# A change to a kernel

A Trainium2 kernel in raw Bass. Each change is traced through the code before it is run; then its result is given, and at the end why.

## The inputs

From the reference program:

~~~python
D_MODEL = 1024
BATCH = 1
SEQ = 256
DEPTH = 1
HEAD_DIM = 64
N_HEADS_DIL = 8
N_HEADS_MOBA = 8
N_HEADS_SELF = N_HEADS_DIL + N_HEADS_MOBA
DIL_WIDTH = N_HEADS_DIL * HEAD_DIM
MOBA_WIDTH = N_HEADS_MOBA * HEAD_DIM
MIX_WIDTH = DIL_WIDTH + MOBA_WIDTH
DILATION_PAIRS = ((128, 1), (512, 4), (2048, 16))
MOBA_BLOCK = 256
MOBA_TOPK = 3
MOBA_QCHUNK = 16
N_BUCKETS = 32
MAX_DISTANCE = 2048
N_MEM = 256
N_HEADS_MEM = 4
HEAD_DIM_MEM = D_MODEL // N_HEADS_MEM
D_FF = 2816
CONV_WIDTH = 3
EPS = 1e-6
NEG_INF = -1e30
DEPTH_2 = 2
GRID_W = 64
CTX_LEN = 256
GLA_HEADS = 4
GLA_DK = 64
GLA_DV = 128
GLA_QK = GLA_HEADS * GLA_DK
GLA_V = GLA_HEADS * GLA_DV
GLA_RANK = 16
GLA_TAU = 16.0
GLA_CHUNK = 64
MLA_HEADS = 4
MLA_D_NOPE = 128
MLA_D_ROPE = 64
MLA_D_V = 128
MLA_D_CQ = 384
MLA_D_CKV = 128
MLA_SCALE = (MLA_D_NOPE + MLA_D_ROPE) ** -0.5
NA_HEADS = 16
NA_HEAD_DIM = 64
NA_KH = 8
NA_KW = 16
ROPE_BASE = 10000.0
Q_BLOCK = 128
N_EVEN = (DEPTH_2 + 1) // 2
N_ODD = DEPTH_2 // 2
def setup_inputs(seed=0):
    out = dict(first_inputs(seed))
    for name, value in second_inputs(seed + 1).items():
        if name != "x":
            out[name + "_2"] = value
    return out
def setup_inputs(seed=0):
    import zlib
    import numpy as np
    out = dict(_drawn_inputs(seed))
    spreads = {}
    factors = {'g_out_dil': 4.93,
     'g_out_moba': 4.853,
     'g_cross': 8.0,
     'g_mem': 8.0,
     'g_ffn': 4.575,
     'conv_b': 6.712,
     'gla_norm_g_2': 8.0,
     'mla_q_norm_g_2': 8.0,
     'mla_kv_norm_g_2': 8.0,
     'na_rpb_2': 5.12}
    for name, (base, spread) in spreads.items():
        noise = np.random.default_rng([zlib.crc32(name.encode()), seed]).standard_normal(out[name].shape)
        drawn = base * np.exp(spread * noise) if base else spread * noise
        out[name] = __import__('jax').numpy.asarray(drawn.astype(out[name].dtype))
    for name, factor in factors.items():
        out[name] = (out[name] * factor).astype(out[name].dtype)
    return out
~~~

## The kernel

This version passes the check below. Parts that the changes do not touch are left out, as marked.

~~~python
from contextlib import ExitStack
import numpy as np
import concourse.bass as bass
from concourse import mybir
F32 = mybir.dt.float32
F32R = mybir.dt.float32r
U32 = mybir.dt.uint32
ALU = mybir.AluOpType
ACT = mybir.ActivationFunctionType
AX = mybir.AxisListType
P = 128
D = 1024
KT = 8
S = 256
# ... lines 15 to 28 left out
    at, out = 0, {}
# ... lines 30 to 75 left out
    at, out = 0, {}
# ... lines 77 to 130 left out
def chunk_floats(c):
    return len(c[1]) * sum(len(x) for _, x in c[2])
# ... lines 133 to 138 left out
    def up(self, name, *events, by=1):
        self.value[name] = self.value.get(name, 0) + by
        for x in events:
            assert x not in self.table, x
            self.table[x] = (name, self.value[name])
        if self.known is None:
            return None, by
        if name not in self.sems:
            self.sems[name] = self.ctx.enter_context(self.nc.semaphore("s_" + name))
        return self.sems[name], by
    def dma(self, name, *events):
        return self.up(name, *events, by=16)
    def at(self, event):
        if self.known is None:
            return None, 0
        name, value = self.known[event]
        if name not in self.sems:
            self.sems[name] = self.ctx.enter_context(self.nc.semaphore("s_" + name))
        return self.sems[name], value
class Counting:
    def op(self, *a, **k):
        return self
    tensor_tensor_reduce = wait_ge = then_inc = dma_start = matmul = transpose = activation = copy = mul = op
# ... lines 162 to 165 left out
        self.aps, self.at, self.where = aps, at, {}
# ... lines 167 to 182 left out
def program(nc, ctx, a_x, a_mem, a_ctx, a_const, a_bucket, a_vec, a_rpb, a_cond, a_piece, a_ada, a_w, a_out):
    PLAN = plan()
    starts = np.cumsum([0] + [P * chunk_floats(c) for c in PLAN])
    CL, CN = const_layout()
    VL, VN = vec_layout()
    def sb(name, n, dt=F32):
        return ctx.enter_context(nc.sbuf_tensor(name, [P, n], dt))
    X = sb("X", KT * T2)[:, :].rearrange("p (k t) -> p k t", k=KT)
    CST = sb("CST", CN)
    VEC = sb("VEC", VN)
    SC = sb("SC", KT * 32)[:, :].rearrange("p (k c) -> p k c", k=KT)
    MOD = sb("MOD", 2 * 72 * 2)[:, :].rearrange("p (l n r) -> p l n r", l=2, r=2)
# ... lines 195 to 200 stand in the diff
    HT = [TMP[i // 2][:, S * (i % 2):S * (i % 2) + S] for i in range(14)]
    STAT_ = sb("STAT", 1024)
    STAT = [STAT_[:, 0:512], STAT_[:, 512:1024]]
    SM = [sb(f"SM{i}", 8)[:, :] for i in range(8)]
    SUM, SQ = sb("SUM", T2)[:, :], sb("SQ", T2)[:, :]
    WF = [sb(f"WF{i}", SLOT)[:, :] for i in range(3)]
    WH = [None, None]
    WL = [None, None]
    for i in range(2):
        WH[i], WL[i] = sb(f"WH{i}", SLOT, F32R)[:, :], sb(f"WL{i}", SLOT, F32R)[:, :]
    with nc.sbuf_tensor("Hh", [P, KT * T2], F32R) as Hh_, nc.sbuf_tensor("Hl", [P, KT * T2], F32R) as Hl_:
        pass
    HAh, HAl = sb("HAh", KT * T2), sb("HAl", KT * T2)
    with nc.sbuf_tensor("HIDh", [P, HALF * T2], F32R) as HIDh_, nc.sbuf_tensor("HIDl", [P, HALF * T2], F32R) as HIDl_:
        pass
    AR = sb("AR", 16912)
    Hh = Hh_[:, :].rearrange("p (k t) -> p k t", k=KT)
    Hl = Hl_[:, :].rearrange("p (k t) -> p k t", k=KT)
    HIDh = HIDh_[:, :].rearrange("p (k t) -> p k t", k=HALF)
    HIDl = HIDl_[:, :].rearrange("p (k t) -> p k t", k=HALF)
    lat, con = slice(0, S), slice(S, T2)
# ... lines 222 to 255 left out
    up, dma, at = sg.up, sg.dma, sg.at
# ... lines 257 to 270 left out
    avg, ident, eps, one = cst("avg"), cst("ident"), cst("eps"), cst("one")
# ... lines 272 to 287 left out
                WL[s][:, 0:n].rearrange("p (k c) -> p k c", k=nk(i)))
    def splits_at(i):
        n = TURN[i]
        if n + 1 < len(WIDE) and WIDE[n + 1] in SECOND or i in SECOND:
            return [WIDE[n + 2]]
        return [WIDE[n + 1]] if n + 1 < len(WIDE) and not (n and WIDE[n - 1] in SECOND) else []
    SECOND = {CH[name][j] for name, j in (("f0_gu", 1), ("f10_gu", 1), ("e_lr", 0), ("f20_gu", 1),
# ... lines 295 to 300 stand in the diff
            return None
        old = WIDE[n - 2]
        same = (nk(old), chunk_floats(PLAN[old])) == (nk(i), chunk_floats(PLAN[i]))
        return ("half", old) if same and q == 0 else ("end", old)
    MOD_TILES = [(0, n) for n in range(24, 72)] + [(1, n) for n in range(72)]
    MOD_AT, first = {}, 0
    for st, n in (("f10", 48), ("f20", 32), ("f11", 40)):
# ... lines 308 to 315 left out
    for st in MOD_AT:
# ... lines 317 to 326 left out
    for h in range(16):
        g, r = (h // 8) * 8, slice(64 * (h % 2), 64 * (h % 2) + 64)
        a = g + (h % 8) // 2
        q, k = QK[r, a, :], QK[r, a + 4, :]
        units1.append({
            "s": [(0, P, [(q[:, 0:P], k[:, 0:P])]), (P, P, [(q[:, P:S], k[:, 0:P])]), (S, P, [(q[:, P:S], k[:, P:S])])], "sk": [("qk", a), ("qk", a + 4)],
            "seg": [(0, P), (P, 384)], "bias": TB[:, h, :], "cols": 384, "bk": [("tb", 2)],
            "pv": [(r, slice(0, P), VT[:, 0, 64 * h:64 * h + 64], 0, P, True, True),
                   (r, slice(P, S), VT[:, 0, 64 * h:64 * h + 64], P, S, True, False),
                   (r, slice(P, S), VT[:, 1, 64 * h:64 * h + 64], S, 384, False, True)],
# ... lines 337 to 346 left out
    for h in range(4):
        units2.append({
# ... lines 349 to 351 left out
            "pv": [(slice(0, P), slice(S * j + P * t, S * j + P * t + P), VM[:, s, S * h + P * j:S * h + P * j + P],
# ... lines 353 to 357 left out
    for h in range(4):
        g = slice(64 * (h % 2), 64 * (h % 2) + 64)
        for r in range(2):
            k0, n = (0, T2) if r == 0 else (S, S)
            for t in range(2):
                c = slice(S * r + P * t, S * r + P * t + P)
                units3.append({
# ... lines 365 to 367 left out
                    "pv": [(slice(0, P), slice(P * t, P * t + P), MV[:, k0 // P + s, P * h:P * h + P], P * s, P * s + P,
# ... lines 369 to 385 left out
    for a in range(8):
        for t in range(2):
            for x in range(2):
                h, g, f = 2 * a + x, slice(64 * x, 64 * x + 64), 128 if t == 0 else 0
                units4.append({
# ... lines 391 to 393 left out
                    "pv": [(g, slice(P * t, P * t + P), NV[:, s, 64 * h:64 * h + 64], P * s, P * s + P, s == 0, s == 3)
# ... lines 395 to 402 left out
    hu = [(Hh[:, k, lat], Hl[:, k, lat]) for k in range(KT)]
    hm = [(Hh[:, k, con], Hl[:, k, con]) for k in range(KT)]
    hf = [(Hh[:, k, :], Hl[:, k, :]) for k in range(KT)]
# ... lines 406 to 411 left out
    def pe_lin(e, i, of, T, tiles, fresh=False, mid=None, wide=2):
# ... lines 413 to 514 left out
    def pe_stat(e, name, T, summed):
        b = ps.take(e, ("stat", name), ("ln", name))
        for i, (ap, ready) in enumerate(summed):
# ... lines 518 to 520 left out
            e.matmul(b[:, 0:T], avg, ap[:, 0:T], start=i == 0, stop=i == len(summed) - 1).then_inc(
# ... lines 522 to 578 left out
        for rows, cols, v, f, to, first, end in u["pv"]:
# ... lines 580 to 625 left out
    def pe_work1(e, what, j):
# ... lines 627 to 630 left out
        elif what == "kb":
            pe_lin(e, CH["kb"][j], au, S, [(("qk", 12 + c), [("qk", 12 + c)]) for c in (2 * j, 2 * j + 1)])
        elif what == "vb":
            pe_lin_t(e, CH["vb"][j], au, [(("vt", 2 + j, t), [("vt", 2 + j, t)]) for t in range(2)])
        elif what == "km":
            pe_lin(e, CH["km"][j], am, S, [(("km", c), [("km", c)]) for c in (2 * j, 2 * j + 1)], fresh=j == 0)
        elif what == "vm":
            pe_lin_t(e, CH["vm"][j], am, [(("vm", j, t), [("vm", j, t)]) for t in range(2)])
        elif what == "ada":
# ... lines 640 to 642 left out
    def pe_ffn(e, name, of, T, begun=None):
# ... lines 644 to 653 left out
                pe_lin(e, CH[name + "_dn"][KT * h + n], hid, T, [((name, "d", h, n), [(name, "x", h, n)])], fresh=n == 0)
                if h == 1 and begun:
                    begun(n)
    def pe_shift(e, st, T):
        b = ps.take(e, (st, "shift"), (st, "shifted", 3))
        e.wait_ge(*at((st, "sum", 3)))
        e.matmul(b[:, 0:T], avg, SUM[:, 0:T], start=True, stop=True).then_inc(*up("stat", (st, "shift")))
# ... lines 661 to 670 stand in the diff
        e.matmul(s2[:, 0:T], avg, TMP[6][:, 0:T], start=False, stop=True).then_inc(*up("stat", (st, "m2")))
        if AFTER[st]:
            pe_idle(e, st, 6 if T == T2 else 5, ident, cst("gmask")[:, 0:512], ("const2",))
    def pe_swiglu(e, st, T, hi_events):
        of = acts(hf, *hi_events)
        for h in range(2):
            pair = [(CH[st + "_gu"][n], T, gate_tiles(st, n)) for n in range(2)]
            if h == 0 and st == "f10":
# ... lines 679 to 688 left out
            elif h == 0:
# ... lines 690 to 700 left out
    def pe_gla_level(e, i):
# ... lines 702 to 712 left out
        for u in range(4):
            for x in range(2):
                g = slice(64 * x, 64 * x + 64)
                c = slice(P * u, P * u + P)
# ... lines 717 to 719 left out
                elif B == S:
                    kc = slice(S * s + P * j, S * s + P * j + P)
                    qc = slice(S * s + P * (1 - j), S * s + P * (1 - j) + P)
                    mm = e.matmul(b[x][:, c], k[g, kc], q[g, qc], start=True, stop=True)
                else:
                    j, r = u // 2, u % 2
                    kc = slice(S * r + P * j, S * r + P * j + P)
# ... lines 727 to 729 left out
    def pe_gla(e, what, h):
        if what == "level":
            pe_gla_level(e, h)
        elif what == "gouts":
            for x in range(2):
# ... lines 735 to 740 left out
                for j in range(2):
                    e.matmul(b[:, lat], vs[j], A_OWN[:, 0, x, j, :], start=j == 0, stop=False, skip_group_check=True)
                for j in range(2):
                    e.matmul(b[:, lat], vs[2 + j], A_CTX[:, x, j, :], start=False, stop=j == 1, skip_group_check=True)
                for j in range(2):
                    m = e.matmul(b[:, con], vs[2 + j], A_OWN[:, 1, x, j, :], start=j == 0, stop=j == 1, skip_group_check=True)
                m.then_inc(*up("gla", ("go", g)))
        elif what == "gnorms":
            for g in (2 * h, 2 * h + 1):
                pe_stat(e, ("g", g), T2, [([SUM, SQ][g % 2], ("gsq", g))])
# ... lines 751 to 825 left out
    def pe_program(e):
# ... lines 827 to 836 left out
        e.matmul(b[0:16, :], vec("relb", 0, 16, 32), BK[:, 0:512], start=True, stop=True).then_inc(*up("stat", ("rowsdone",)))
# ... lines 838 to 869 left out
    def act_half(e, i, q):
# ... lines 871 to 875 left out
        e.copy(h[:, k0:k1, :], src[:, k0:k1, :]).then_inc(*up("w_hi", ("hi", i, q)))
# ... lines 877 to 886 left out
    def act_root(e, name, T, n, which, *after):
        r = STAT[which][:, 0:T]
        e.wait_ge(*at(("stat", name)))
        for x in after:
            e.wait_ge(*at(x))
        e.activation(r, ps["stat", name][:, 0:T], ACT.Ln, scale=D / n, bias=eps).then_inc(*up("ln", ("ln", name)))
        e.wait_ge(*at(("ln", name)))
        e.activation(r, r, ACT.Exp, scale=-0.5).then_inc(*up("root", ("root", name)))
# ... lines 895 to 904 left out
    def act_qk(e, j):
        b = ps["qk", j]
        e.wait_ge(*at(("done", ("qk", j))))
        e.copy(by_tile(QK[:, j, :]), turned(b) if j // 4 % 2 == 0 else by_tile(b)).then_inc(*up("a_evict", ("qk", j)))
# ... lines 909 to 920 left out
    def act_attention(e, name, units, scale, work, do, end):
        n = len(units)
        for i in range(n + 3):
            if 0 <= i - 1 < n:
                act_exps(e, name, i - 1, units[i - 1], scale)
            if i < n and units[i]["bias"] is not None and units[i]["cols"] < units[i]["seg"][-1][1]:
                c, w = units[i]["cols"], units[i]["seg"][-1][1]
                e.wait_ge(*at((name, "bias", i)))
                e.mul(TMP[i % 3][:, c:w], ps[name, "s", i][:, c:w], scale).then_inc(*up("rest", (name, "rest", i)))
            for item in work[i]:
                do(e, *item)
            if 0 <= i - 2 < n:
# ... lines 933 to 936 left out
                e.copy(pt_slot(name, i - 2)[:, 0:w], ps[name, "t", i - 2][:, 0:w]).then_inc(*up("pt", (name, "pt", i - 2)))
# ... lines 938 to 940 left out
    def act_work1(e, what, j):
        if what == "mem":
            for k in (2 * j, 2 * j + 1):
                e.wait_ge(*at(("mt", k)))
                e.copy(hm[k][0], HT[12 + k % 2]).then_inc(*up("h_hi", ("mh", k)))
        elif what in ("qb", "kb"):
            act_splits(e, CH[what][j])
            act_qk(e, (8 if what == "qb" else 12) + 2 * j)
        elif what == "vb":
# ... lines 950 to 952 left out
        elif what == "km":
            act_splits(e, CH["km"][j])
            act_evict(e, KM[:, 2 * j, :], ("km", 2 * j), ("rows",)).then_inc(*up("a_evict", ("km", 2 * j)))
        elif what == "vm":
# ... lines 957 to 959 left out
    def act_y_high(e, k):
        e.wait_ge(*at(("yt", k)))
        e.wait_ge(*at(("end", CH["vb"][1])))
        e.copy(hu[k][0], X[:, k, con]).then_inc(*up("h_hi", ("yh", k)))
    def act_y(e, k, b):
        e.wait_ge(*at(("mt", k)))
        if k == 0:
            e.wait_ge(*at(("ml", 7)))
        e.copy(by_tile(X[:, k, con]), turned(b)).then_inc(*up("a_evict", ("y", k)))
        r = k % 4
        after = [("y", k)]
        if r == 0 and k:
            after.append(("stat", ("y", 0)))
        if r == 3:
            after.append(("ysum2", k - 2))
        act_square(e, HT[10] if r == 0 else HT[11 + r % 2], X[:, k, con], ("ysq", k), *after)
        if k > 4:
            act_y_high(e, k - 5)
        if r == 3:
            act_root(e, ("y", k // 4), S, 512, k // 4, *([("ul", 7)] if k == 3 else [("mt", 7)]))
    def act_o(e, h, b):
        for j in range(2):
            e.copy(hu[2 * h + j][0], b[:, S * j:S * j + S]).then_inc(*up("h_hi", ("oh", 2 * h + j)))
    def act_highs(e, of, slots, to, source, ready=()):
        for x in ready:
            e.wait_ge(*at(x))
        for k in of:
            e.wait_ge(*at((source, k)))
            e.copy(hu[k][0], slots[k]).then_inc(*up("h_hi", (to, k)))
    def act_f0(e):
        act_silus(e)
        for h in range(2):
            for j in range(HALF):
# ... lines 993 to 998 left out
                e.activation(t, ps["f0", "g", n][:, 0:S], ACT.Identity, bias=vec("cb", n), scale=vec("cw2", n)).then_inc(
# ... lines 1000 to 1005 left out
                e.copy(HIDh[:, j, lat], t).then_inc(*up("hid_hi", ("f0", "hidh", n)))
            if h:
                act_logs(e)
            for n in range(KT):
                act_splits(e, CH["f0_dn"][KT * h + n])
                if h == 0:
# ... lines 1012 to 1016 left out
                    e.activation(t, X[:, n, con], ACT.Identity, bias=MOD[:, 0, n, 1:2], scale=MOD[:, 0, KT + n, 1:2]).then_inc(
                        *up("ctx_t", ("cxa", n)))
                    e.wait_ge(*at(("cxa", n)))
                    e.copy(Hh[:, n, con], t).then_inc(*up("h_hi", ("cxh", n)))
                else:
                    act_square(e, HT[4 + n], X[:, n, lat], ("fsq", n), ("f0", "x", 1, n))
# ... lines 1023 to 1025 left out
        for k in range(KT):
            e.wait_ge(*at(("f10t", k)))
            e.activation(Hh[:, k, lat], HT[k % 4], ACT.Identity, bias=MOD[:, 0, k, 0:1]).then_inc(*up("h_hi", ("f10h", k)))
    def act_collect(e, st, k, T):
        out = SQ if k == 0 else TMP[6] if k == 7 else TMP[3 + k % 3]
        after = [(st, "shifted", k) if k < 4 else (st, "x", k)]
        if k in (4, 5, 6):
            after.append((st, "sq", k - 3))
        act_square(e, out[:, 0:T], X[:, k, 0:T], (st, "xsq", k), *after)
# ... lines 1035 to 1041 left out
        act_norm(e, st, T)
    def act_norm(e, st, T):
        t, r = TMP[4][:, 0:T], STAT[0][:, 0:T]
        s1 = ps[st, "m1"]
        e.wait_ge(*at((st, "m1")))
        e.activation(t, s1[:, 0:T], ACT.Square).then_inc(*up("square", (st, "musq")))
        e.copy(SUM[:, 0:T], s1[:, 0:T]).then_inc(*up("mean", (st, "mu")))
# ... lines 1049 to 1055 stand in the diff
            t = TMP[k % 3]
# ... lines 1057 to 1063 stand in the diff
                    e.activation(t[:, c], X[:, k, c], ACT.Identity, bias=sh, scale=up_).then_inc(*up("mod_t", (st, "mt2", k, r)))
                else:
                    e.activation(Hh[:, k, c], t[:, c], ACT.Identity, bias=sh).then_inc(
                        *up("h_hi", (st, "mh", k, r), *([(st + "h", k)] if r == T // S - 1 else [])))
            if k:
                e.wait_ge(*at((st, "mt2", k, T // S - 1)))
                e.copy(Hh[:, k, 0:T], t[:, 0:T]).then_inc(*up("h_hi", (st + "h", k)))
# ... lines 1071 to 1073 left out
    def act_swiglu(e, st, T, end=False):
        act_silus(e)
        for h in range(2):
            for j in range(HALF):
# ... lines 1078 to 1080 left out
                if n == 0 and st in ("f10", "f20"):
# ... lines 1082 to 1087 left out
                if h and j == 0:
                    e.wait_ge(*at(("end", CH[st + "_dn"][KT - 1])))
                e.copy(HIDh[:, j, 0:T], t[:, 0:T]).then_inc(*up("hid_hi", (st, "hidh", n)))
            if h:
                act_logs(e)
            for n in range(KT):
                act_splits(e, CH[st + "_dn"][KT * h + n])
# ... lines 1095 to 1100 stand in the diff
            e.wait_ge(*at(("stat", name)))
            for x in after:
                e.wait_ge(*at(x))
            e.activation(STAT[which], ps["stat", name], ACT.Ln, scale=D / n, bias=eps).then_inc(*up("ln", ("ln", name)))
        for name, _, which, _ in norms:
            e.wait_ge(*at(("ln", name)))
            e.activation(STAT[which], STAT[which], ACT.Exp, scale=-0.5).then_inc(*up("root", ("root", name)))
    def act_gla(e, what, h):
        if what == "level":
# ... lines 1110 to 1112 left out
            if B >= S:
                for x in range(2):
# ... lines 1115 to 1118 left out
                    if B == S:
                        e.copy(view(A_OWN[:, 0, x, 0, :], P, [1024, 2], [128, 2], [1, P]),
                               view(b, 0, [S, 2], [P, 2], [1, P])).then_inc(*up("a_own", ("own", h, x)))
                    else:
                        e.copy(A_CTX[:, x, :, :], b.rearrange("p (j i) -> p j i", j=2)).then_inc(*up("a_own", ("own", h, x)))
        elif what == "gouts":
            for g in (2 * h, 2 * h + 1):
                e.wait_ge(*at(("go", g)))
                for x in [("gnd", g - 2), ("stat", ("g", g - 2))] if h else [("end", CH["uqr"][0])]:
                    e.wait_ge(*at(x))
                e.copy(GO[g % 2], ps["go", g]).then_inc(*up("a_evict", ("gox", g)))
                e.activation([SUM, SQ][g % 2], ps["go", g], ACT.Square).then_inc(*up("square", ("gsq", g), ("gn", g)))
        elif what == "gnorms":
            act_roots(e, *[(("g", g), P, g % 2, [("gt", g - 2)] if h else [("qr", g % 2)]) for g in (2 * h, 2 * h + 1)])
    def act_decays(e, i):
        if GLA[i][2] > 1:
            lv = LV[gla_slot(i)]
            e.wait_ge(*at(("gla", "e4", i)))
            e.activation(lv, lv, ACT.Exp, scale=1.0 / 16.0).then_inc(*up("gla_exp", ("gla", "exp", i)))
    def act_even(e):
# ... lines 1139 to 1149 left out
        e.copy(TMP[6][0:32, :], b[64:96, :]).then_inc(*up("a_evict", ("lrt",)))
        e.wait_ge(*at(("krrot",)))
        e.copy(KR[0:64, con], b[0:64, con]).then_inc(*up("a_evict", ("krc",)))
# ... lines 1153 to 1156 left out
        for i, (d, n) in enumerate(GATES):
            e.wait_ge(*at(("gabs", d, n)))
            e.activation(TMP[i], TMP[i], ACT.Exp, scale=-1.0).then_inc(*up("decay", ("gexp", d, n)))
# ... lines 1160 to 1172 left out
        for i in range(2):
# ... lines 1174 to 1180 left out
            if i == 0:
                for k in range(4):
                    e.wait_ge(*at(("cs", k)))
                    e.copy(CH_[k], CR[:, k, :]).then_inc(*up("h_hi", ("ch", k)))
# ... lines 1185 to 1191 left out
        for j in range(2):
            e.wait_ge(*at(("qrrot", j)))
            e.copy(QR[:, j, con], ps["qr", j][:, con]).then_inc(*up("a_evict", ("qrc", j)))
# ... lines 1195 to 1212 left out
        def end(e, hr, b):
            h, r = hr
            e.copy(Hh[:, h, S * r:S * r + S], b[:, 0:S]).then_inc(*up("h_hi", ("mlh", h, r)))
        act_attention(e, "mla", units3, 192 ** -0.5, work3, act_gla, end)
        e.wait_ge(*at(("mla", "weigh", 15)))
        for h in range(4):
            e.wait_ge(*at(("gnd", h)))
            e.copy(Hh[:, 4 + h, :], GR[:, h, :]).then_inc(*up("h_hi", ("goh", h)))
# ... lines 1221 to 1230 left out
    def act_no(e, k, src):
        e.wait_ge(*at(("end", CH["n_v"][3])))
        e.copy(by_tile(hu[k][0]), turned(src)).then_inc(*up("h_hi", ("noh", k)))
    def act_na_work(e, what, i):
# ... lines 1235 to 1237 left out
        elif what == "nq":
            act_splits(e, CH["n_q"][i])
            e.wait_ge(*at(("done", ("nq", 2 * i))))
            e.copy(by_tile(NQ[:, 2 * i, :]), turned(ps["nq", 2 * i])).then_inc(*up("a_evict", ("nq", 2 * i)))
        elif what == "nv":
# ... lines 1243 to 1249 left out
    def act_odd(e):
        for what in ("nkq", "nq", "nv"):
            act_na_work(e, what, 0)
        def end(e, k, b):
            if k < 5:
                e.copy(NQ[:, k, :], b[:, 0:S]).then_inc(*up("a_evict", ("noe", k)))
# ... lines 1256 to 1268 left out
    def act_program(e):
        act_logs(e)
        for k in range(KT):
            act_square(e, HT[0] if k == 0 else HT[1 + (k - 1) % 6], X[:, k, lat], ("xsq", k), ("x", k // 4),
                       *([("xsum", 1)] if k == 7 else []))
        act_half(e, WIDE[0], 0)
        e.wait_ge(*at(("const",)))
        act_root(e, "x", S, D, 0)
        slots = [HT[7 + k % 6] for k in range(KT)]
        act_highs(e, range(KT), slots, "uh", "ut")
        for c in range(2):
            act_splits(e, CH["qa"][c])
            act_qk(e, 2 * c)
# ... lines 1282 to 1287 stand in the diff
                e.activation(SC[:, :, 1], vec("c_ctx", 0, 8), ACT.Silu).then_inc(*up("silu", ("silu",)))
                act_logs(e)
            act_qk(e, 4 + 2 * c)
        for k in range(KT):
            act_square(e, HT[k], X[:, k, con], ("msq", k), ("mem",), *([("stat", "x")] if k == 0 else [("ul", 7)] if k == 7 else []))
        for c in range(2):
            act_splits(e, CH["va"][c])
# ... lines 1295 to 1302 left out
        for c in range(4):
            if c:
                act_splits(e, CH["wout"][c])
            for j in (2 * c, 2 * c + 1):
                if j == 7:
                    act_half(e, CH["qm"][0], 0)
                act_square(e, HT[j], X[:, j, lat], ("wsq", j), ("wx", j))
# ... lines 1310 to 1321 left out
        for c in range(4):
            act_splits(e, CH["wo"][c])
            for j in (2 * c, 2 * c + 1):
                act_square(e, HT[j], X[:, j, lat], ("osq", j), ("ox", j))
# ... lines 1326 to 1332 left out
        act_swiglu(e, "f10", T2)
        act_modulate(e, "mix0", "f10", 0, 3, T2)
        act_even(e)
        act_modulate(e, "f20", "mix0", 0, 6, T2)
        act_swiglu(e, "f20", T2)
        act_modulate(e, "f11", "f20", 1, 0, T2)
        act_swiglu(e, "f11", T2)
        act_modulate(e, "mix1", "f11", 1, 3, T2)
# ... lines 1341 to 1352 left out
    def dve_low(e, out, src, hi, done, event):
        e.wait_ge(*at(done))
        e.tensor_tensor(out, src, hi.bitcast(F32), ALU.subtract).then_inc(*up("h_lo", event))
    def dve_scaled(e, t, x, gain, root, event, *after):
        for y in after:
            e.wait_ge(*at(y))
        e.scalar_tensor_tensor(out=t, in0=x, scalar=gain, in1=root, op0=ALU.mult, op1=ALU.mult).then_inc(*up("scaled", event))
    def dve_norm(e, root, gain, slots, to, hi, lo):
        e.wait_ge(*at(("root", root)))
        e.wait_ge(*at(("vec",)))
        for k in range(KT + 1):
            if k < KT:
                dve_scaled(e, slots[k], X[:, k, lat], vec(gain, k), STAT[0][:, 0:S], (to, k), *([(lo, k - 6)] if k >= 6 else []))
            if k:
                dve_low(e, hu[k - 1][1], slots[k - 1], hu[k - 1][0], (hi, k - 1), (lo, k - 1))
# ... lines 1368 to 1376 left out
    def dve_mod_row(e, q):
        e.wait_ge(*at(("adat", q)))
        e.tensor_reduce(MOD[:, 0, 4 * q:4 * q + 4, :], view(ps["adat", q], 0, [P, 4], [1, 2], [32, 4]), AX.X, ALU.add).then_inc(
            *up("mod_row", ("modr", q)))
    def dve_pieces(e, *pieces):
        for p in pieces:
# ... lines 1383 to 1385 left out
            elif p % 2:
# ... lines 1387 to 1425 left out
    def dve_divide(e, name, i, u):
        sm, p = SM[i % 8], TMP[i % 3]
        for g, (c0, c1) in enumerate(u["seg"]):
# ... lines 1429 to 1432 left out
            e.tensor_scalar(p[:, c0:c1], p[:, c0:c1], sm[:, 4 + g:5 + g], None, ALU.mult).then_inc(
                *up("div", *([(name, "div", i)] if over else [])))
    def dve_top(e, name, i, u, scale):
# ... lines 1436 to 1446 left out
        for g, (c0, c1) in enumerate(u["seg"]):
            over = g == len(u["seg"]) - 1
            m = sm[:, g:g + 1]
            if u["bias"] is not None:
                e.tensor_reduce(m, src[:, c0:c1], AX.X, ALU.max, negate=True).then_inc(
                    *up("top", *([(name, "top", i)] if over else [])))
            else:
                e.tensor_reduce(m, src[:, c0:c1], AX.X, ALU.max, negate=True).then_inc(*up("raw_top", (name, "raw", i, g)))
                e.wait_ge(*at((name, "raw", i, g)))
                e.tensor_scalar(m, m, scale, None, ALU.mult).then_inc(*up("top", *([(name, "top", i)] if over else [])))
    def dve_attention(e, name, units, scale, work, do, end):
        n = len(units)
        for i in range(n + 3):
            if i < n and units[i]["bias"] is not None:
                dve_bias(e, name, i, units[i], scale)
            if 0 <= i - 1 < n:
                dve_divide(e, name, i - 1, units[i - 1])
            if i < n:
                dve_top(e, name, i, units[i], scale)
# ... lines 1466 to 1469 left out
    def dve_work1(e, what, j):
        if what == "mem":
            for k in (2 * j, 2 * j + 1):
                dve_scaled(e, HT[12 + k % 2], X[:, k, con], vec("g_mem", k), STAT[1][:, 0:S], ("mt", k), ("root", "mem"),
                           *([("ml", k - 2)] if k >= 2 else []))
            for k in (2 * j, 2 * j + 1):
                dve_low(e, hm[k][1], HT[12 + k % 2], hm[k][0], ("mh", k), ("ml", k))
        elif what in ("qb", "kb"):
            dve_splits(e, CH[what][j])
            dve_qk(e, (8 if what == "qb" else 12) + 2 * j + 1)
        elif what == "km":
            dve_splits(e, CH["km"][j])
            dve_evict(e, KM[:, 2 * j + 1, :], ("km", 2 * j + 1), ("rows",))
        elif what in ("vb", "vm"):
            dve_splits(e, CH[what][j])
        elif what == "ada":
            dve_pieces(e, j)
    def dve_y(e, k, b):
        if k > 4:
            dve_low(e, hu[k - 5][1], X[:, k - 5, con], hu[k - 5][0], ("yh", k - 5), ("yl", k - 5))
        if k >= 4:
            dve_scaled(e, X[:, k - 4, con], X[:, k - 4, con], vec("g_out", k - 4), STAT[0][:, 0:S], ("yt", k - 4), ("root", ("y", 0)))
    def dve_o(e, h, b):
        for j in range(2):
            k = 2 * h + j
            dve_low(e, hu[k][1], b[:, S * j:S * j + S], hu[k][0], ("oh", 2 * h + 1), ("ol", k))
    def dve_add(e, j, tile, *events):
        e.wait_ge(*at(("done", tile)))
        e.tensor_tensor(X[:, j, lat], X[:, j, lat], ps[tile][:, 0:S], ALU.add).then_inc(*up("x", *events))
    def dve_f0(e):
        for h in range(2):
            for j in range(HALF):
# ... lines 1502 to 1508 left out
                e.scalar_tensor_tensor(out=t[:, 1:S], in0=ps["f0", "g", n][:, 0:S - 1], scalar=vec("cw1", n), in1=t[:, 1:S],
                                       op0=ALU.mult, op1=ALU.add).then_inc(*up("conv", ("conv1", n)))
                e.wait_ge(*at(("conv1", n)))
                e.scalar_tensor_tensor(out=t[:, 2:S], in0=ps["f0", "g", n][:, 0:S - 2], scalar=vec("cw0", n), in1=t[:, 2:S],
                                       op0=ALU.mult, op1=ALU.add).then_inc(*up("conv", ("f0", "conv", n), ("f0", "ga", n)))
                e.wait_ge(*at(("f0", "silu", n)))
                e.wait_ge(*at(("done", ("f0", "u", n))))
                e.tensor_tensor(t, t, ps["f0", "u", n][:, 0:S], ALU.mult).then_inc(*up("gated", ("f0", "m", n)))
                e.wait_ge(*at(("f0", "hidh", n)))
                e.tensor_tensor(HIDl[:, j, lat], t, HIDh[:, j, lat].bitcast(F32), ALU.subtract).then_inc(
# ... lines 1519 to 1525 left out
        e.wait_ge(*at(("root", "final")))
        for k in range(KT + 1):
            if k < KT:
                e.wait_ge(*at(("fsq", k)))
                dve_scaled(e, X[:, k, lat], X[:, k, lat], vec("g_final", k), STAT[0][:, 0:S], ("xf", k))
# ... lines 1531 to 1534 left out
                e.tensor_scalar(HT[k % 4], X[:, k, lat], MOD[:, 0, KT + k, 0:1], None, ALU.mult).then_inc(*up("scaled", ("f10t", k)))
            if k:
                e.wait_ge(*at(("f10h", k - 1)))
                e.scalar_tensor_tensor(out=Hl[:, k - 1, lat], in0=HT[(k - 1) % 4], scalar=MOD[:, 0, k - 1, 0:1],
                                       in1=Hh[:, k - 1, lat].bitcast(F32), op0=ALU.add, op1=ALU.subtract).then_inc(
                    *up("h_lo", ("f10l", k - 1)))
    def dve_centre(e, before, k, T):
        e.wait_ge(*at((before, "xsq", k)))
        e.tensor_tensor(X[:, k, 0:T], X[:, k, 0:T], SUM[:, 0:T], ALU.subtract).then_inc(*up("x", (before, "x_mu", k)))
    def dve_modulate(e, st, before, l, g, T):
        root = STAT[0]
        e.wait_ge(*at(("mod", l, g)))
        for k in range(KT + 1):
            if k < KT:
                t = TMP[0]
# ... lines 1550 to 1560 stand in the diff
            if k == 1:
                for r in range(T // S):
                    c = slice(S * r, S * r + S)
                    e.wait_ge(*at((st, "mh", 0, r)))
# ... lines 1565 to 1570 stand in the diff
        e.tensor_tensor(X[:, 0, 0:T], X[:, 0, 0:T], root[:, 0:T], ALU.mult).then_inc(*up("scaled", (st, "res", 0)))
    def dve_shift(e, st, T, tiles):
        b = ps[st, "shift"]
        for k in tiles:
            e.wait_ge(*at((st, "shift")))
            e.wait_ge(*at((st, "x" if k < 4 else "x0", k)) if k < 4 or st[0] == "f" else at((st, "res", k)))
            e.scalar_tensor_tensor(out=X[:, k, 0:T], in0=b[:, 0:T], scalar=-2.0, in1=X[:, k, 0:T], op0=ALU.mult,
                                   op1=ALU.add).then_inc(*up("x", (st, "shifted", k)))
    def dve_collect(e, st, k, T):
# ... lines 1580 to 1584 left out
        e.tensor_tensor(SUM[:, 0:T], X[:, 0, 0:T] if k == 1 else SUM[:, 0:T], X[:, k, 0:T], ALU.add).then_inc(
            *up("sum", (st, "total", k), *([(st, "sum", 6)] if k == 6 else [])))
        if k >= 4:
            e.wait_ge(*at((st, "xsq", k)))
            e.wait_ge(*at((st, "sq", k - 1)))
            e.tensor_tensor(SQ[:, 0:T], SQ[:, 0:T], TMP[3 + k % 3][:, 0:T], ALU.add).then_inc(*up("d_sq", (st, "sq", k)))
    def dve_gated(e, st, l, g, T, j, tile, event, *after):
# ... lines 1592 to 1594 left out
        for r in range(T // S):
            c = slice(S * r, S * r + S)
            e.scalar_tensor_tensor(out=X[:, j, c], in0=ps[tile][:, c], scalar=MOD[:, l, 8 * g + j, r:r + 1], in1=X[:, j, c],
                                   op0=ALU.mult, op1=ALU.add).then_inc(*up("x", *([event] if r == T // S - 1 else [])))
    def dve_early(e, st, j, T):
        if j in (1, 2, 3):
            e.wait_ge(*at((st, "x", j)))
            if j > 1:
                e.wait_ge(*at((st, "sum", j - 1)))
            e.tensor_tensor(SUM[:, 0:T], X[:, 0, 0:T] if j == 1 else SUM[:, 0:T], X[:, j, 0:T], ALU.add).then_inc(
                *up("sum", (st, "sum", j)))
# ... lines 1606 to 1615 left out
    def dve_swiglu(e, st, l, g, T):
        for h in range(2):
            for j in range(HALF):
# ... lines 1619 to 1625 left out
                e.tensor_tensor(t, t, ps[st, "u", n][:, 0:T], ALU.mult).then_inc(*up("gated", (st, "m", n)))
# ... lines 1627 to 1629 left out
            for n in range(KT):
                dve_splits(e, CH[st + "_dn"][KT * h + n])
                if h == 0:
                    if st in MOD_AT:
                        dve_mod_step(e, st, HALF + n)
                    dve_gated(e, st, l, g + 2, T, n, (st, "d", h, n), (st, "x0", n), ("mod", l, g),
                              *([("xf", n), ("ctx",)] if st == "f10" else [(st, "res", n)]))
# ... lines 1637 to 1642 stand in the diff
                    dve_shift(e, st, T, (2 * n - 8, 2 * n - 7))
                for k in {4: (0, 1), 5: (2, 3), 6: (4, 5, 6)}.get(n, ()):
                    dve_collect(e, st, k, T)
        dve_end_norm(e, st, T)
    def dve_mixer_out(e, st, name, l, T):
        for c in range(4):
            dve_splits(e, CH[name][c])
# ... lines 1650 to 1655 left out
            for j in (2 * c, 2 * c + 1):
                dve_gated(e, st, l, 5, T, j, (st, "d", j), (st, "x", j), (st, "res" if j < 4 else "shifted", j), ("mod", l, 3))
# ... lines 1658 to 1687 left out
    def dve_keys(e, i):
# ... lines 1689 to 1694 left out
        if B <= S:
            e.tensor_tensor(dk, dk, GK[:, n, :], ALU.mult).then_inc(*up("gla_k", ("gla", "k", i)))
        else:
            two = view(dk, 0, [S, 2], [1, S])
            e.tensor_tensor(two, two, view(GK[:, n, S:T2], 0, [0, 2], [1, S]), ALU.mult).then_inc(*up("gla_k", ("gla", "k", i)))
    def dve_gla(e, what, h):
        if what == "level":
# ... lines 1702 to 1704 left out
            for x in range(2 if B <= P else 0):
# ... lines 1706 to 1709 left out
                if B == 1:
# ... lines 1711 to 1713 left out
                    e.tensor_tensor(dst, src, mask, ALU.mult).then_inc(*up("d_own", ("own", h, x)))
# ... lines 1715 to 1719 left out
        elif what == "gnorms":
            for g in (2 * h, 2 * h + 1):
                e.wait_ge(*at(("root", ("g", g))))
                e.wait_ge(*at(("gox", g)))
                e.scalar_tensor_tensor(out=GO[g % 2], in0=GO[g % 2], scalar=vec("gla_g"), in1=STAT[g % 2], op0=ALU.mult,
                                       op1=ALU.mult).then_inc(*up("scaled", ("gt", g)))
            for g in (2 * h, 2 * h + 1):
                e.wait_ge(*at(("gt", g)))
                e.wait_ge(*at(("grs", g)))
                e.tensor_tensor(GR[:, g, :], GO[g % 2], GR[:, g, :], ALU.mult).then_inc(*up("gla_out", ("gnd", g)))
    def dve_rotate(e, dst, rows, b, tile, t1, t2, products, turned_):
# ... lines 1731 to 1733 left out
        e.tensor_tensor(t1[0:rows, 0:S], b[0:rows, 0:S], cst("rope_c", rows), ALU.mult)
        for x in range(0, rows, 32):
            y = x ^ 32
            m = e.tensor_tensor(t2[y:y + 32, 0:S], b[x:x + 32, 0:S], CST[x:x + 32, o:o + S], ALU.mult)
# ... lines 1738 to 1842 left out
    def dve_program(e):
# ... lines 1844 to 1907 left out
        e.wait_ge(*at(("f21", "root")))
        for k in range(KT):
# ... lines 1910 to 1912 left out
            e.tensor_tensor(X[:, k, lat], X[:, k, lat], STAT[0][:, 0:S], ALU.mult).then_inc(*up("x", ("out", k)))
# ... lines 1914 to 1927 left out
    def pool_collect(e, st, k, T):
        if k in (1, 2, 3):
            e.wait_ge(*at((st, "xsq", k)))
            e.wait_ge(*at((st, "xsq", 0) if k == 1 else (st, "sq", k - 1)))
            e.tensor_tensor(SQ[:, 0:T], SQ[:, 0:T], TMP[3 + k % 3][:, 0:T], ALU.add).then_inc(*up("p_sq", (st, "sq", k)))
# ... lines 1933 to 1953 left out
    def pool_decays(e, i):
# ... lines 1955 to 1960 left out
        if B <= S:
            e.tensor_tensor(dq, dq, GQ[:, n, :], ALU.mult).then_inc(*up("gla_q", ("gla", "q", i)))
        else:
            two = view(dq, 0, [S, 2], [1, S])
            e.tensor_tensor(two, two, view(GQ[:, n, 0:S], 0, [0, 2], [1, S]), ALU.mult).then_inc(*up("gla_q", ("gla", "q", i)))
# ... lines 1966 to 2012 left out
    def pool_program(e):
        k0, k1 = halves(WIDE[0])[1]
        e.wait_ge(*at(("wf", WIDE[0])))
        e.tensor_scalar(parts_of(WIDE[0])[0][:, k0:k1, :], staged(WIDE[0])[:, k0:k1, :], 1.0, None, ALU.mult).then_inc(
# ... lines 2017 to 2041 left out
        for h in range(2):
            for j in range(HALF):
                pool_splits(e, CH["f0_gu"][HALF * h + j])
            for n in range(KT):
                pool_splits(e, CH["f0_dn"][KT * h + n])
                if h == 0:
                    e.wait_ge(*at(("cxh", n)))
                    e.tensor_tensor(Hl[:, n, con], HT[12 + n % 2], Hh[:, n, con].bitcast(F32), ALU.subtract).then_inc(
# ... lines 2050 to 2094 left out
    def sp_program(e):
        c1 = CL["gmask"][0]
        tiles = a_x.rearrange("p (k t) -> p k t", k=KT)
        for i in range(2):
            k = slice(4 * i, 4 * i + 4)
            e.dma_start(X[:, k, lat], tiles[:, k, :]).then_inc(*dma(f"x{i}", ("x", i)))
# ... lines 2101 to 2106 left out
        e.dma_start(X[:, :, con], a_mem.rearrange("p (k t) -> p k t", k=KT)).then_inc(*dma("mem", ("mem",)))
# ... lines 2108 to 2110 left out
        for i in range(3, len(PLAN)):
# ... lines 2112 to 2115 left out
            if i == CH["f0_gu"][0] + 3:
                e.wait_ge(*at(("yl", 7)))
                e.dma_start(X[:, :, con], a_ctx.rearrange("p (k t) -> p k t", k=KT)).then_inc(*dma("ctx", ("ctx",)))
# ... lines 2119 to 2124 left out
        for i in range(2):
            k = slice(4 * i, 4 * i + 4)
            e.wait_ge(*at(("out", 4 * i + 3)))
            e.dma_start(out[:, k, :], X[:, k, lat]).then_inc(*dma(f"out{i}", ("out_done", i)))
# ... lines 2129 to 2211 left out
~~~

## The check

Each version is built for the chip and then run in the instruction-level simulator with its race detector on. The run must end, and the outputs must be finite and agree with the reference within bounds. A version can fail by a data race, a semaphore race, a deadlock, NaN or inf, wrong values, a read of memory that it has not written, or a refusal by the build. The simulator fills memory that was never written with NaN and refuses most reads of bytes that still belong to an earlier tile.

## Change 1, to the kernel above

~~~diff
--- before.py
+++ after.py
@@ -195,6 +195,7 @@
     with nc.sbuf_tensor("LAT", [P, 8 * 512], F32R) as LAT_:
         pass
     ROW = sb("ROW", 512)[:, :]
+    avg_r = sb("AVG", P, F32R)[:, :]
     TMPS = sb("TMP", 7 * 512)
     TMP = [TMPS[:, 512 * i:512 * i + 512] for i in range(7)]
     WIDE_TMP = [TMPS[:, 1536:2560], TMPS[:, 2560:3584]]
@@ -295,6 +296,7 @@
                                           ("f11_gu", 1), ("n_q", 0), ("f21_gu", 1))}
     AFTER = {"f10": CH["e_lr"][0], "mix0": CH["f20_gu"][1], "f20": CH["f11_gu"][1], "f11": CH["n_q"][0], "mix1": CH["f21_gu"][1],
              "f21": None}
+    ROUNDED = ("f10", "f20", "f11")
     def slot_freed(i, q):
         n = TURN[i]
         if n < 2:
@@ -661,10 +663,19 @@
     def pe_means(e, st, T):
         s1 = ps.take(e, (st, "m1"), (st, "mu"))
         s2 = ps.take(e, (st, "m2"), (st, "var"))
-        e.wait_ge(*at((st, "sum", 6)))
-        e.matmul(s1[:, 0:T], avg, SUM[:, 0:T], start=True, stop=False)
-        e.wait_ge(*at((st, "sq", 6)))
-        e.matmul(s2[:, 0:T], avg, SQ[:, 0:T], start=True, stop=False).then_inc(*up("stat", (st, "sumread")))
+        if st in ROUNDED:
+            e.wait_ge(*at(("avg",)))
+            e.wait_ge(*at((st, "suml")))
+            e.matmul(s1, avg_r, Hh[:, 6, :], start=True, stop=False)
+            e.matmul(s1, avg_r, Hl[:, 6, :], start=False, stop=False)
+            e.wait_ge(*at((st, "sql")))
+            e.matmul(s2, avg_r, Hh[:, 7, :], start=True, stop=False)
+            e.matmul(s2, avg_r, Hl[:, 7, :], start=False, stop=False)
+        else:
+            e.wait_ge(*at((st, "sum", 6)))
+            e.matmul(s1[:, 0:T], avg, SUM[:, 0:T], start=True, stop=False)
+            e.wait_ge(*at((st, "sq", 6)))
+            e.matmul(s2[:, 0:T], avg, SQ[:, 0:T], start=True, stop=False)
         e.wait_ge(*at((st, "x", 7)))
         e.matmul(s1[:, 0:T], avg, X[:, 7, 0:T], start=False, stop=True).then_inc(*up("stat", (st, "m1")))
         e.wait_ge(*at((st, "xsq", 7)))
@@ -1049,7 +1060,10 @@
         e.wait_ge(*at((st, "var")))
         e.activation(r, t, ACT.Ln, bias=cst("eps_post")).then_inc(*up("ln", (st, "ln")))
         e.wait_ge(*at((st, "ln")))
-        e.activation(r, r, ACT.Exp, scale=-0.5).then_inc(*up("root", (st, "root")))
+        for h in range(T // S):
+            c = slice(S * h, S * h + S)
+            e.activation(r[:, c], r[:, c], ACT.Exp, scale=-0.5).then_inc(
+                *up("root", (st, "root", h), *([(st, "root")] if h == T // S - 1 else [])))
     def act_modulate(e, st, before, l, g, T):
         e.wait_ge(*at(("mod", l, g)))
         for k in range(KT):
@@ -1057,7 +1071,7 @@
             for r in range(T // S):
                 c = slice(S * r, S * r + S)
                 up_, sh = MOD[:, l, 8 * (g + 1) + k, r:r + 1], MOD[:, l, 8 * g + k, r:r + 1]
-                e.wait_ge(*at((st, "res", k) if k else (st, "mt", r)))
+                e.wait_ge(*at((st, "res", k) if k > 1 else (st, "res", 1, r) if k else (st, "mt", r)))
                 if k:
                     if k >= 3:
                         e.wait_ge(*at((st + "l", k - 3)))
@@ -1095,6 +1109,11 @@
                 if h:
                     for k in {4: (0, 1), 5: (2, 3), 6: (4, 5, 6)}.get(n, ()):
                         act_collect(e, st, k, T)
+            if h and st in ROUNDED:
+                e.wait_ge(*at((st, "sum", 6)))
+                e.copy(Hh[:, 6, :], SUM).then_inc(*up("h_hi", (st, "sumh")))
+                e.wait_ge(*at((st, "sq", 6)))
+                e.copy(Hh[:, 7, :], SQ).then_inc(*up("h_hi", (st, "sqh")))
         act_last(e, st, T)
     def act_roots(e, *norms):
         for name, n, which, after in norms:
@@ -1282,6 +1301,7 @@
         for c in range(2):
             act_splits(e, CH["ka"][c])
             if c == 0:
+                e.copy(avg_r, avg).then_inc(*up("avg", ("avg",)))
                 e.wait_ge(*at(("vec",)))
                 e.wait_ge(*at(("zeros",)))
                 e.activation(SC[:, :, 0], vec("c", 0, 8), ACT.Silu)
@@ -1550,11 +1570,14 @@
                 if k > 1:
                     dve_centre(e, before, k, T)
                 e.wait_ge(*at((before, "x_mu", k)))
-                if k:
+                if k > 1:
                     e.tensor_tensor(X[:, k, 0:T], X[:, k, 0:T], root[:, 0:T], ALU.mult).then_inc(*up("scaled", (st, "res", k)))
+                elif k:
+                    e.tensor_tensor(X[:, 1, lat], X[:, 1, lat], root[:, lat], ALU.mult).then_inc(
+                        *up("scaled", (st, "res", 1, 0), *([] if T > S else [(st, "res", 1)])))
                 else:
-                    e.wait_ge(*at((before, "root")))
                     for r in range(T // S):
+                        e.wait_ge(*at((before, "root", r)))
                         c = slice(S * r, S * r + S)
                         e.scalar_tensor_tensor(out=t[:, c], in0=X[:, k, c], scalar=MOD[:, l, 8 * (g + 1) + k, r:r + 1],
                                                in1=root[:, c], op0=ALU.mult, op1=ALU.mult).then_inc(*up("scaled", (st, "mt", r)))
@@ -1565,6 +1588,9 @@
                     e.scalar_tensor_tensor(out=Hl[:, 0, c], in0=TMP[0][:, c], scalar=MOD[:, l, 8 * g, r:r + 1],
                                            in1=Hh[:, 0, c].bitcast(F32), op0=ALU.add, op1=ALU.subtract).then_inc(
                         *up("h_lo", *([(st + "l", 0)] if r == T // S - 1 else [])))
+                if T > S:
+                    e.tensor_tensor(X[:, 1, con], X[:, 1, con], root[:, con], ALU.mult).then_inc(
+                        *up("scaled", (st, "res", 1, 1), (st, "res", 1)))
             elif k:
                 i = k - 1
                 dve_low(e, Hl[:, i, 0:T], TMP[i % 3][:, 0:T], Hh[:, i, 0:T], (st + "h", i), (st + "l", i))
@@ -1637,6 +1663,9 @@
                     continue
                 if n == 4:
                     dve_shift(e, st, T, (4, 5, 6, 7))
+                if n == 7 and st in ROUNDED:
+                    dve_low(e, Hl[:, 6, :], SUM, Hh[:, 6, :], (st, "sumh"), (st, "suml"))
+                    dve_low(e, Hl[:, 7, :], SQ, Hh[:, 7, :], (st, "sqh"), (st, "sql"))
                 dve_gated(e, st, l, g + 2, T, n, (st, "d", h, n), (st, "x", n), (st, "x0" if n < 4 else "shifted", n))
                 dve_early(e, st, n, T)
                 if n in (4, 5):
~~~

### Trace

**Step 1. The hunks in order.**
- Allocation: `avg_r = sb("AVG", P, F32R)`, 128 columns, placed between `ROW` and `TMP`.
- `ROUNDED` names f10, f20 and f11.
- `pe_means`: for those stages, four F32R matmuls on `Hh`/`Hl` tiles 6 and 7 into the banks m1 and m2. The event `sumread` goes.
- `act_norm`: the Exp on `STAT[0]` is cut into halves, with events `(st,"root",h)`.
- `act_modulate`: tile 1 waits `(st,"res",1,r)`.
- `act_swiglu`: copies of `SUM` and `SQ` to `Hh[:,6]` and `Hh[:,7]`.
- `act_program`: `e.copy(avg_r, avg)`, event `avg`.
- `dve_modulate`: tile 1's multiply is cut into lat and con.
- `dve_swiglu`: two `dve_low` at n == 7.

**Step 2. The root halves.** With T = 512, ACT emits Exp on columns 0:256, event `root,0`, then on 256:512, events `root,1` and `root`. DVE waits `(before,"root",r)` inside its r loop, so `mt 0` reads only the first half while ACT may still write the second; the bytes are disjoint. With T = 256 one trip gives `root,0` and `root` together, so `at(("f21","root"))` still resolves. This holds.

**Step 3. Tile 1 in two parts.** At k = 1 DVE multiplies `X[:,1,lat]`, event `res,1,0`. It then waits `mh 0,0` and `mh 0,1`, writes `Hl[:,0]`, and multiplies con, events `res,1,1` and `res,1`.
ACT issues both `mh` of k = 0 before it waits `res,1,0`. Could this be a cycle? No: `mh` depends only on `mt`, which DVE issued at k = 0. DVE has waited `root,1` at k = 0 before reading `root[:, con]`. For T = 256 the list `[] if T > S else [(st,"res",1)]` supplies `res,1`, and ACT asks only r = 0. At k = 2 and k = 7 the old `res,k` remains.

**Step 4. Cycle through the new splits?** DVE at h = 1, n = 6 runs `dve_collect` for 4, 5 and 6, giving `sum 6` and `sq 6`. ACT ran `act_collect` for 6 at its own n = 6, so `xsq 6` does not wait on the new copies. After its n = 7 weight splits ACT waits `sum 6`, copies, waits `sq 6`, copies. DVE at n = 7 waits `sumh` and `sqh` and only then computes `x 7`. ACT needs `x 7` only after the copies. PE's down matmul 7 does not need `x 7` in the printed lines. No cycle is seen; the split helpers are left out.

**Step 5. Are `Hh` and `Hl` tiles 6 and 7 free?** The gate/up matmuls read them. `sum 6` follows `x 6`, which follows the `done` of down tile 6, and MATMULs complete in program order, so the gate/up reads are finished. The next `act_modulate` writes tile 6 after `res,6`, which follows the root, which follows m1 and m2. Closed. `dve_low(e, out, src, hi, done, event)` matches its new arguments, and both moving operands are [128, 512].

**Step 6. `sumread`.** No printed line waits on it. A wait in a part left out would fail as a missing key; that cannot be read here. `e.copy(SUM[:, 0:T], s1...)` waits m1, and m1 follows PE's wait on `suml`, so the reads of `SUM` are ordered.

**Step 7. Where does `avg_r` lie?** The lines above it are:
`with nc.sbuf_tensor("LAT", [P, 8 * 512], F32R) as LAT_: pass`. The context ends at once, so its bytes return to the allocator and the next allocations take them, while `LAT_` stays a usable name. The same device gives `Hh_`+`Hl_` (2 × 4096) the bytes of `HAh`+`HAl` (2 × 4096).
Before the change the successors were `ROW` 512 + `TMP` 3584 = 4096 columns, exactly 8·512. So LAT was ROW and the seven TMP tiles.
Now ROW is columns 0:512, AVG is 512:640, and TMP is 640:4224. LAT still covers 0:4096. AVG is therefore inside LAT, the first 128 columns of its tile 1. The other tiles meet TMP shifted by 128: tile 2 meets the tail of `TMP[0]` and the head of `TMP[1]`.

**Step 8. Who writes LAT, and when?** The view lines are left out. The 8 tiles of F32R fit a high and a low copy of four 512-column tiles, and `act_even` makes the high ones: `for k in range(4): ... e.copy(CH_[k], CR[:, k, :])`, 384 + 128 latent channels. That identification is inferred from the sizes and the name. `avg_r` is written once, in `act_program` at c == 0 of `ka`, and nowhere again.
- f10: `act_swiglu(e,"f10",T2)` precedes `act_even`, so `avg_r` is intact and the means are right.
- mix0: not in `ROUNDED`; uses `avg` from the constants.
- f20: `pe_means` runs `e.matmul(s1, avg_r, Hh[:, 6, :], ...)` after `act_even` has put latents into columns 512:640. f11 does the same.

No order saves this: the overwrite always comes before the f20 read.

**Step 9. What f20 computes.** The stationary operand is now a latent tile C[p, m] of mixed sign instead of the averaging constant. m2[m, t] becomes Σ_p C[p, m]·SQ[p, t], plus the small correct term of tile 7. SQ is positive, so the sign follows the columns of C and many rows m come out negative. The mean is also large and random, and `musq` is its square, which the variance takes away. Then `e.activation(r, t, ACT.Ln, bias=cst("eps_post"))` takes the logarithm of a negative number, unless a left-out line clamps `var`. That gives NaN.

**Step 10. Does the shift also race?** Tiles of LAT now touch the tail of the TMP tile one lower. A wait that freed only one TMP tile would be too narrow. Beyond the wait for `("cs", k)`, the waits around `CH_` and its low parts are left out, so this is possible but not shown. No refusal follows either: F32R with F32R in each matmul, ACT and DVE write the rounded operands, and the growth is 512 bytes per partition.

**Step 11. Weighing.** The handshakes of steps 2 to 5 hold. The fault met on every schedule is that `avg_r` shares bytes with LAT and is overwritten before f20 and f11 read it. The likeliest visible result is a negative variance under Ln, hence NaN; finite wrong values come second if the variance is clamped, and a race over the shifted TMP tiles third.

Verdict before the run: it produces NaN or inf (chance of passing: 6 in 100).

### Result

The version read memory that it had not written, or went out of bounds.

~~~text
RuntimeError: Attempt to read data for sbuf tensor AVG (id: 13) accessed memory that's potentially conflicting with
  - LAT (line 195, 
~~~

## Trying a fix

Steps 7 and 8 found this fault. The message names `AVG` (id 13) as the tensor being read and `LAT`, line 195, as the one in conflict, then is cut. These are the overlapping 128 columns of step 7. A repair must keep `ROW` and `TMP` adjacent, with `AVG` outside them.

~~~diff
--- before.py
+++ after.py
@@ -196,6 +196,6 @@
         pass
     ROW = sb("ROW", 512)[:, :]
+    TMPS = sb("TMP", 7 * 512)
     avg_r = sb("AVG", P, F32R)[:, :]
-    TMPS = sb("TMP", 7 * 512)
     TMP = [TMPS[:, 512 * i:512 * i + 512] for i in range(7)]
     WIDE_TMP = [TMPS[:, 1536:2560], TMPS[:, 2560:3584]]
~~~

`LAT` again covers exactly `ROW` 512 plus `TMP` 3584 = 4096 columns, and `AVG` follows at column 4096, so nothing of `LAT` reaches it. The space total is that of the failing version, which was built. `Hh`, `Hl`, `HIDh` and `HIDl` keep their partners. The remaining risk is a race around the removed `sumread` or the new copies, or accuracy lost to F32R, hidden because the run stopped early. The traced waits make a pass likely. Chance of passing: 87 in 100.

The patched version passed the check.

The pass bears out the placement: with `AVG` behind `TMP`, the read is no longer refused. The patch cures the fault and gives up no part of the change; it was not run on a chip. The cause's "must keep `ROW` and `TMP` adjacent" goes too far: the refusal shows only that `AVG`, written once before `act_even`, has to lie outside `LAT`, and whether the shifted `TMP` tiles did harm was not tested alone.

## Why change 1 failed

The rule that decides is that most reads of bytes holding another tensor's data are refused; it comes from the check's text and the message. What protected these lines before the change was that `pe_means` read the constant `avg`, which is no part of the `LAT` range. Which read was refused is not printed; likely it is the f20 matmul, since the writes through `LAT_` probably come from `act_even`. A chip would be harmed too (not run): if latents overwrite `avg_r`, the means of f20 and f11 come from them.

The trace in hindsight. The forecast was wrong in kind, though the cause was found. It foresaw NaN, while the run stopped at a refused read of `AVG`. Step 7 decided the cause, and its columns recount correctly.

Steps 9 and 11 carried the bad data through to "hence NaN"; the text of the check says the simulator "refuses most reads of bytes that still belong to an earlier tile", and the read of `AVG` was refused, so that arithmetic did not decide the result. Step 10 says "No refusal follows either", which is false for the run: it looked only at dtypes, writers and size. Step 11 did not weigh this refusal at all.

Step 8 rested on left-out view lines and inferred the writer from sizes and a name; the message confirms the `LAT` conflict, not the writer. Step 9's signs of the latents were a guess. Step 10's doubt about the shifted `TMP` goes in the patched version, where 512 + 3584 = 4096 lines up again. The handshakes of steps 2 to 6 lie unchanged in the patched version, which passed.

To carry over. When a new buffer is allocated after a scope that closes at once but whose name is still used, add up the columns that follow. A value that is still to be read after writes through the alias has to lie outside the bytes that those writes touch. The simulator refuses most reads of bytes that another tensor has overwritten, and such a refusal comes before a NaN computed from them can appear.
